# A change to a kernel

A Trainium2 kernel in Tile for eight cores. Each change is traced through the code before it is run; then its result is given, and at the end why.

## The inputs

From the reference program:

~~~python
D_MODEL = 1024
BATCH = 1
SEQ = 1024
DEPTH = 1
DSA_HEADS = D_MODEL // 128
DSA_HEAD_DIM = 64
DSA_LATENT = D_MODEL // 8
IDX_HEADS = 4
IDX_DIM = 32
TOPK_MAX = 256
DIFF_HEADS = D_MODEL // 256
DIFF_QK_DIM = 64
DIFF_V_DIM = 2 * DIFF_QK_DIM
DSA_OUT = DSA_HEADS * DSA_HEAD_DIM
DIFF_OUT = DIFF_HEADS * DIFF_V_DIM
MIX_WIDTH = DSA_OUT + DIFF_OUT
IN_SPLITS = (DSA_HEADS * DSA_HEAD_DIM,
             DSA_LATENT,
             IDX_HEADS * IDX_DIM,
             IDX_DIM,
             IDX_HEADS,
             DIFF_HEADS * 2 * DIFF_QK_DIM,
             DIFF_HEADS * 2 * DIFF_QK_DIM,
             DIFF_HEADS * DIFF_V_DIM)
IN_WIDTH = sum(IN_SPLITS)
Q_BLOCK = 128
N_GROUPS = 4
EXPERTS_PER_GROUP = 8
N_EXPERTS = N_GROUPS * EXPERTS_PER_GROUP
EXPERT_TOPK = 2
D_EXPERT = D_MODEL // 4
EPS = 1e-6
kernel_name = "hybrid_dsa_diffattn_hmoe_block"
_drawn_inputs = setup_float32
def setup_float32(seed: int = 0) -> dict:
    key = jax.random.key(0)
    ks = jax.random.split(key, 26)
    f32 = jnp.float32
    D = D_MODEL
    def nrm(k, shape, std):
        return jax.random.normal(k, shape, f32) * std
    def gain(k, shape):
        return 1.0 + 0.05 * jax.random.normal(k, shape, f32)
    return {
        "x": nrm(ks[0], (BATCH, SEQ, D), 1.0),
        "c": nrm(ks[1], (BATCH, D), 1.0),
        "w_ada": nrm(ks[2], (DEPTH, D, 6 * D), 0.5 * D ** -0.5),
        "b_ada": nrm(ks[3], (DEPTH, 6 * D), 0.02),
        "g_attn": gain(ks[4], (DEPTH, D)),
        "w_in": nrm(ks[5], (DEPTH, D, IN_WIDTH), D ** -0.5),
        "g_kv": gain(ks[6], (DEPTH, DSA_LATENT)),
        "w_uk": nrm(ks[7], (DEPTH, DSA_HEADS, DSA_LATENT, DSA_HEAD_DIM), DSA_LATENT ** -0.5),
        "w_uv": nrm(ks[8], (DEPTH, DSA_HEADS, DSA_LATENT, DSA_HEAD_DIM), DSA_LATENT ** -0.5),
        "lam_q1": nrm(ks[9], (DEPTH, DIFF_QK_DIM), 0.1),
        "lam_k1": nrm(ks[10], (DEPTH, DIFF_QK_DIM), 0.1),
        "lam_q2": nrm(ks[11], (DEPTH, DIFF_QK_DIM), 0.1),
        "lam_k2": nrm(ks[12], (DEPTH, DIFF_QK_DIM), 0.1),
        "g_sub": gain(ks[13], (DEPTH, DIFF_V_DIM)),
        "w_out": nrm(ks[14], (DEPTH, MIX_WIDTH, D), MIX_WIDTH ** -0.5),
        "g_moe": gain(ks[15], (DEPTH, D)),
        "w_group": nrm(ks[16], (DEPTH, D, N_GROUPS), D ** -0.5),
        "b_group": nrm(ks[17], (DEPTH, N_GROUPS), 0.01),
        "w_router": nrm(ks[18], (DEPTH, D, N_EXPERTS), D ** -0.5),
        "b_router": nrm(ks[19], (DEPTH, N_EXPERTS), 0.01),
        "w_gate": nrm(ks[20], (DEPTH, N_EXPERTS, D, D_EXPERT), D ** -0.5),
        "w_up": nrm(ks[21], (DEPTH, N_EXPERTS, D, D_EXPERT), D ** -0.5),
        "w_down": nrm(ks[22], (DEPTH, N_EXPERTS, D_EXPERT, D), D_EXPERT ** -0.5),
        "g_final": gain(ks[23], (D,)),
    }
def setup_float32(seed=0):
    import zlib
    import numpy as np
    out = dict(_drawn_inputs(seed))
    spreads = {}
    factors = {'g_kv': 7.386,
     'lam_q1': 8.0,
     'lam_k1': 8.0,
     'lam_k2': 43.744,
     'g_sub': 5.134,
     'g_moe': 3.457,
     'b_group': 8.0,
     'b_router': 8.0,
     'lam_q2': 8.0}
    for name, (base, spread) in spreads.items():
        noise = np.random.default_rng([zlib.crc32(name.encode()), seed]).standard_normal(out[name].shape)
        drawn = base * np.exp(spread * noise) if base else spread * noise
        out[name] = __import__('jax').numpy.asarray(drawn.astype(out[name].dtype))
    for name, factor in factors.items():
        out[name] = (out[name] * factor).astype(out[name].dtype)
    return out
def setup_inputs():
    return {k: jnp.asarray(v).astype(jnp.bfloat16) for k, v in setup_float32(0).items()}
~~~

## The kernel

This version passes the check below. Parts that the changes do not touch are left out, as marked.

~~~python
import ml_dtypes
import numpy as np
import concourse.bass as bass
import concourse.tile as tile
from concourse import mybir
from concourse.kernels.custom_comms.mesh import (
    tile_mesh_allgather_device,
    tile_mesh_alltoall_device,
)
F32 = mybir.dt.float32
BF = mybir.dt.bfloat16
F16 = mybir.dt.float16
I32 = mybir.dt.int32
ALU = mybir.AluOpType
AF = mybir.ActivationFunctionType
AX = mybir.AxisListType
# ... lines 17 to 22 stand in the diff
    return {
        "c": (None, t),
        "w_ada": (None, t, None),
    }
def dbg(tc, name, ap):
    pass
def kernel(tc, ins, outs):
    nc = tc.nc
    V, S, T, G = nc.vector, nc.scalar, nc.tensor, nc.gpsimd
    out = outs[0]
    pid = nc.sync.partition_id()
    c_qtok = nc.inline_tensor(
        (8 * np.arange(128)[None, :] + np.arange(8)[:, None]).astype(np.float32), name="cst_qtok"
# ... lines 36 to 50 stand in the diff
    cc[:, 256:512] = np.arange(256)[None, :]
    cc[:, 512] = np.arange(128)
    cc[:, 513:521] = 128 * np.arange(8)[None, :] + np.arange(128)[:, None] + 1
    cc[:, 521:529] = np.arange(8)[None, :]
    cc[:, 529:545] = np.repeat(128.0 + 256 * np.arange(4), 4)[None, :]
    cc[:, 545:549] = 128 * np.arange(4)[None, :]
    c_cc = nc.inline_tensor(cc, name="cst_all")
    moe_w = tc.tile_pool(name="moew", bufs=1)
    const = tc.tile_pool(name="const", bufs=1)
    psA = tc.tile_pool(name="psA", bufs=2, space=bass.MemoryType.PSUM)
    psB = tc.tile_pool(name="psB", bufs=4, space=bass.MemoryType.PSUM)
    dr = tc.tile_pool(name="dr", bufs=1, space=bass.MemoryType.DRAM)
    with moe_w as mw, const as cp, psA as pa, psB as pb, dr as dp:
        def big():
            return pa.tile([128, 1024], F32, name="big")
        def one(dt=F32, n=512):
            return pb.tile([128, n], dt, name="one")
        with tc.tile_pool(name="att", bufs=1) as ap_, tc.tile_pool(name="wk", bufs=2) as wk:
            kg_cm = tc.tile_pool(name="kg", bufs=1, side="right")
            kg = kg_cm.__enter__()
            prj_cm = tc.tile_pool(name="prj", bufs=1)
            pj = prj_cm.__enter__()
            ct = cp.tile([128, 1], BF, name="ct")
            nc.sync.dma_start(ct[:], ins["c"][:, :].rearrange("o p -> p o"))
            x = cp.tile([128, 1024], BF, name="x")
            nc.sync.dma_start(
                x[:], ins["x"][0].rearrange("(p r) d -> p r d", r=8)[:, bass.ds(pid, 1), :].rearrange("p o d -> p (o d)")
            )
            cst = cp.tile([128, 660], F32, name="cst")
            nc.scalar.dma_start(cst[:], c_cc[:, :])
            ident = cst[:, 0:128]
            iot = cst[:, 256:512]
            vecs = cp.tile([66, 128], BF, name="vecs")
            nc.scalar.dma_start(vecs[0:48, :], ins["b_ada"][0].rearrange("(j p) -> j p", p=128))
            nc.scalar.dma_start(vecs[48:56, :], ins["g_attn"][0].rearrange("(j p) -> j p", p=128))
# ... lines 86 to 92 stand in the diff
            wsrc = ins["w_in"][0].rearrange("(k p) c -> p k c", p=128)
# ... lines 94 to 103 stand in the diff
            V.memset(onesb[:], 1.0)
            ones16 = cp.tile([128, 128], F16, name="ones16")
            V.memset(ones16[:], 1.0)
            zero16 = cp.tile([128, 128], F16, name="zero16")
            V.memset(zero16[:], 0.0)
            identb = cp.tile([128, 128], BF, name="identb")
            V.tensor_copy(identb[:], ident)
            ident16 = cp.tile([128, 128], F16, name="ident16")
            V.tensor_copy(ident16[:], ident)
            trib = cp.tile([128, 128], BF, name="trib")
# ... lines 114 to 119 stand in the diff
            V.reciprocal(ctf[:, 2:3], ctf[:, 1:2])
            V.tensor_tensor(ctf[:, 3:4], ctf[:, 2:3], ct[:], ALU.mult)
            c2 = wk.tile([128, 2], BF, name="c2")
            V.tensor_copy(c2[:, 0:1], ctf[:, 3:4])
            V.tensor_tensor(c2[:, 1:2], ctf[:, 3:4], c2[:, 0:1], ALU.subtract)
            pm = one()
            for j in range(48):
# ... lines 127 to 151 stand in the diff
            T.transpose(pv[:], vecs[:], identb[0:66, 0:66])
            vT = cp.tile([128, 66], F32, name="vT")
            V.tensor_copy(vT[:], pv[:])
            mod0 = wk.tile([128, 48], F32, name="mod0")
            V.tensor_reduce(mod0[:], modg[:].rearrange("p r j -> p j r"), AX.X, ALU.add)
            mod = cp.tile([128, 48], F32, name="mod")
            V.tensor_tensor(mod[:], mod0[:], vT[:, 0:48], ALU.add)
            A1 = cp.tile([128, 8], F32, name="A1")
            V.scalar_tensor_tensor(A1[:], mod[:, 8:16], 1.0, vT[:, 48:56], ALU.add, ALU.mult)
            A2 = cp.tile([128, 8], F32, name="A2")
            V.scalar_tensor_tensor(A2[:], mod[:, 32:40], 1.0, vT[:, 56:64], ALU.add, ALU.mult)
            gs08 = cp.tile([128, 1], F32, name="gs08")
            V.tensor_scalar(gs08[:], vT[:, 65:66], 0.8, None, ALU.mult)
            def rows(col0, name):
                t = cp.tile([128, 1024], F32, name=name)
                pr = big()
                for j in range(8):
                    dg = wk.tile([128, 128], F32, name="dg")
                    G.tensor_scalar(dg[:], ident, mod[:, col0 + j : col0 + j + 1], None, ALU.mult)
# ... lines 171 to 207 stand in the diff
                for k in range(8):
                    for t in range(2):
                        T.matmul(dst, cols(k), h16[:, t, k, :], start=(n == 0), stop=(n == 15))
                        n += 1
            def split(hi, lo, src):
                S.copy(hi, src)
                V.tensor_tensor(lo, src, hi, ALU.subtract)
            wik4 = pj.tile([128, 8, 4, 32], BF, name="wik4")
            V.tensor_copy(wik4[:], w_in[:, :, 768:800].unsqueeze(2).to_broadcast([128, 8, 4, 32]))
            wiq4 = pj.tile([128, 4, 8, 4, 32], BF, name="wiq4")
            for h in range(4):
                V.tensor_copy(
                    wiq4[:, h], w_in[:, :, 640 + 32 * h : 672 + 32 * h].unsqueeze(2).to_broadcast([128, 8, 4, 32])
                )
            sb1 = kg.tile([128, 384], F16, name="sb1")
            p = one()
            projT(p[:, 0:128], lambda k: wik4[:, k].rearrange("p a b -> p (a b)"))
            S.copy(sb1[:, 0:128], p[:, 0:128])
            for g in (32, 96):
                V.tensor_tensor(sb1[g : g + 32, 0:128], p[g : g + 32, 0:128], sb1[g : g + 32, 0:128], ALU.subtract)
            p = one()
            projT(p[:, 0:128], lambda k: w_in[:, k, 512:640])
            sq = wk.tile([128, 128], F32, name="sq")
            S.square(sq[:], p[:, 0:128])
            p2 = one()
# ... lines 233 to 239 stand in the diff
            K1 = kg.tile([128, 8, 384], F16, name="K1")
            tile_mesh_allgather_device(tc, K1[:], sb1[:], "R p f -> S p R f", replica_groups=GROUPS)
            sb2 = kg.tile([128, 8, 128], F16, name="sb2")
            for f in range(8):
                p = one()
                projT(p[:, 0:128], lambda k: w_in[:, k, 1316 + 128 * f : 1444 + 128 * f])
                S.copy(sb2[:, f, :], p[:, 0:128])
            K2 = kg.tile([128, 8, 1024], F16, name="K2")
# ... lines 248 to 253 stand in the diff
                projT(p[:, 0:128], lambda k: wiq4[:, h, k].rearrange("p a b -> p (a b)"))
                S.copy(iqS[:, h], p[:, 0:128])
                V.tensor_tensor(iqS[64:128, h], p[64:128, 0:128], iqS[64:128, h], ALU.subtract)
            iw = ap_.tile([128, 4], F32, name="iw")
            p = one()
            n = 0
            for k in range(8):
                for t in range(2):
                    T.matmul(p[:, 0:4], h16[:, t, k, :], w_in[:, k, 800:804], start=(n == 0), stop=(n == 15))
                    n += 1
            V.tensor_scalar(iw[:], p[:, 0:4], 0.5 * 32.0**-0.5, None, ALU.mult)
            dq16 = ap_.tile([128, 2, 4, 128], F16, name="dq16")
            fq16 = ap_.tile([128, 4, 128], F16, name="fq16")
            for f in range(4):
                p = one()
                projT(p[:, 0:128], lambda k: w_in[:, k, 128 * f : 128 * (f + 1)])
                split(dq16[:, 0, f], dq16[:, 1, f], p[:, 0:128])
            for f in range(4):
                p = one()
                projT(p[:, 0:128], lambda k: w_in[:, k, 804 + 128 * f : 932 + 128 * f])
                S.copy(fq16[:, f], p[:, 0:128])
            ukT = ap_.tile([128, 4, 128], BF, name="ukT")
            pu = pb.tile([128, 512], BF, name="one")
            for f in range(4):
                T.transpose(
                    pu[:, 128 * f : 128 * (f + 1)], w_uk[:, 2 * f : 2 * f + 2, :].rearrange("p a b -> p (a b)"), identb[:]
                )
            V.tensor_copy(ukT[:].rearrange("p a b -> p (a b)"), pu[:])
            qa = ap_.tile([128, 2, 8, 128], F16, name="qa")
            pq = big()
            for h in range(8):
                b0 = 64 * (h % 2)
                for t in range(2):
                    T.matmul(
# ... lines 288 to 290 left out
                        start=(t == 0),
                        stop=(t == 1),
                    )
            split(qa[:, 0].rearrange("p a b -> p (a b)"), qa[:, 1].rearrange("p a b -> p (a b)"), pq[:])
# ... lines 295 to 317 stand in the diff
            for h in range(4):
                p = big()
                for f in range(2):
                    T.matmul(
                        p[:, 512 * f : 512 * (f + 1)], iqS[:, h, :], IN[:, 512 * f : 512 * (f + 1)], start=True, stop=True
                    )
                rel = a2.tile([128, 1024], F32, name="junk")
                S.activation(rel[:], p[:], AF.Relu)
                if h == 0:
                    V.tensor_scalar(sc[:], rel[:], iw[:, 0:1], None, ALU.mult)
                else:
                    V.scalar_tensor_tensor(sc[:], rel[:], iw[:, h : h + 1], sc[:], ALU.mult, ALU.add)
            dbg(tc, "sc", sc[:])
# ... lines 331 to 365 stand in the diff
            V.max(t8[:], wn[:])
            jj = wk.tile([128, 1], F32, name="jj")
            V.tensor_scalar(jj[:], cnt[:], -1.0, 255.0, ALU.mult, ALU.add)
            oh = wk.tile([128, 8], F32, name="oh")
            V.tensor_scalar(oh[:], cst[:, 521:529], jj[:], None, ALU.is_equal)
            V.tensor_tensor(oh[:], oh[:], t8[:], ALU.mult)
            thr = wk.tile([128, 1], F32, name="thr")
# ... lines 373 to 380 stand in the diff
            Vn = a2.tile([128, 2, 8, 128], F16, name="Vn")
            Fv = a2.tile([128, 8, 4, 128], F16, name="Fv")
            def chunk(t, lo_, kc):
                return t[:, :, lo_ + 16 * kc : lo_ + 16 * kc + 16].rearrange("c r p -> c p r")
            KN = a2.tile([128, 2, 1024], F16, name="KN")
            FN = a2.tile([128, 4, 1024], F16, name="FN")
            for t in range(2):
                V.tensor_copy(
                    KN[:, t].rearrange("c (p r) -> c p r", r=8),
                    K1[:, :, 128 + 128 * t : 256 + 128 * t].rearrange("c r p -> c p r"),
                )
            for t in range(4):
                S.copy(
# ... lines 394 to 396 left out
            for t in range(2):
                pz = pb.tile([128, 8, 128], F16, name="one")
                for kc in range(8):
# ... lines 400 to 406 stand in the diff
                )
                pz = pb.tile([128, 8, 128], F16, name="one")
                for kc in range(8):
                    T.transpose(pz[:, kc, :], fvn[:, 128 * kc : 128 * kc + 128], ident16[:])
                V.tensor_copy(Fv[:, :, h, :], pz[:])
            kg_cm.__exit__(None, None, None)
            wo_cm = tc.tile_pool(name="wo", bufs=1, side="right")
            wo = wo_cm.__enter__()
            w_out = wo.tile([128, 8, 1024], BF, name="w_out")
            nc.sync.dma_start(w_out[:], ins["w_out"][0].rearrange("(k p) c -> p k c", p=128))
            def attention(kind):
                dsa = kind == 0
                mask = mneg if dsa else cbb
                M = wk.tile([128, 8], F32, name="M")
                for i in range(8):
                    p = big()
                    m0 = 64 * (i // 4)
# ... lines 424 to 430 stand in the diff
                            T.matmul(
                                o,
                                fq16[m0 : m0 + 64, i % 4, :],
                                FN[m0 : m0 + 64, i % 4, 512 * f : 512 * f + 512],
                                start=False,
# ... lines 436 to 453 stand in the diff
                    p = big()
# ... lines 455 to 467 stand in the diff
                                    o[:, i - 4 * g, :],
# ... lines 469 to 483 stand in the diff
                        p[:].rearrange("k (g c) -> k g c", g=2)[:, :, 0 : 4 * n],
                        AF.Exp,
                        scale=0.125,
                    )
                    for g in range(2):
# ... lines 489 to 498 stand in the diff
                                T.matmul(
# ... lines 500 to 517 stand in the diff
                        for t in range(2):
                            T.matmul(
                                po[b0 : b0 + 64, 128 * (h // 2) : 128 * (h // 2) + 128],
                                w_uv[:, h, :],
                                ol[:, t, 512 * (h % 2) + 128 * (h // 2) : 512 * (h % 2) + 128 * (h // 2) + 128],
                                start=(t == 0),
                                stop=(t == 1),
                                skip_group_check=True,
                            )
                    split(
# ... lines 528 to 534 stand in the diff
                    S.square(sqd[:], av[:].rearrange("p a b -> p (a b)"))
                    ps = one()
# ... lines 537 to 543 stand in the diff
                    )
                    split(
                        oT[:, 0, 4:8].rearrange("p a b -> p (a b)"), oT[:, 1, 4:8].rearrange("p a b -> p (a b)"), on[:]
                    )
# ... lines 548 to 555 stand in the diff
                for t in range(2):
                    for f in range(2):
                        T.matmul(
# ... lines 559 to 564 left out
            x2 = cp.tile([128, 1024], F32, name="x2")
            V.tensor_tensor(x2[:], po[:], ga[:], ALU.mult)
            V.tensor_tensor(x2[:], x2[:], x[:], ALU.add)
            dbg(tc, "x2", x2[:])
            r2 = rstd_of(x2[:], "b")
            xn2 = a2.tile([128, 1024], F32, name="xn")
            V.tensor_scalar(xn2[:], x2[:], r2[:], None, ALU.mult)
            pt = big()
            for j in range(8):
                T.transpose(pt[:, 128 * j : 128 * (j + 1)], xn2[:, 128 * j : 128 * (j + 1)], ident)
            h2T = a2.tile([128, 8, 128], F32, name="hT")
            for j in range(8):
                V.tensor_scalar(
                    h2T[:, j, :],
                    pt[:, 128 * j : 128 * (j + 1)],
                    A2[:, j : j + 1],
                    mod[:, 24 + j : 25 + j],
# ... lines 582 to 584 left out
            h2Tb = a2.tile([128, 8, 128], BF, name="h2Tb")
            S.copy(h2Tb[:], h2T[:])
            pl = one()
            for k in range(8):
                T.matmul(pl[:, 0:36], h2T[:, k, :], wr[:, k, :], start=(k == 0), stop=(k == 7))
            ph = pb.tile([128, 1024], BF, name="one")
            for k in range(8):
                T.transpose(ph[:, 128 * k : 128 * k + 128], h2Tb[:, k, :], identb[:])
            h2b = cp.tile([128, 1024], BF, name="h2b")
            V.tensor_copy(h2b[:], ph[:])
            h2d = dp.tile([1024, 1024], BF, name="h2d")
            tile_mesh_allgather_device(tc, h2d[:], h2b[:], "R p d -> S (R p) d", replica_groups=GROUPS)
            lg = wk.tile([128, 36], F32, name="lg")
            V.tensor_tensor(lg[:], pl[:, 0:36], rb[:], ALU.add)
            dbg(tc, "lg", lg[:])
            gmx = wk.tile([128, 4], F32, name="gmx")
            V.tensor_reduce(gmx[:, 0:1], lg[:, 0:4], AX.X, ALU.max)
            V.tensor_scalar(gmx[:, 1:2], gmx[:, 0:1], -1.0, None, ALU.mult)
            ge4 = wk.tile([128, 4], F32, name="ge4")
            S.activation(ge4[:], lg[:, 0:4], AF.Exp, bias=gmx[:, 1:2])
            V.tensor_reduce(gmx[:, 2:3], ge4[:], AX.X, ALU.add)
            V.reciprocal(gmx[:, 3:4], gmx[:, 2:3])
# ... lines 607 to 609 left out
            V.tensor_tensor(
                em[:],
                lg[:, 4:36].rearrange("p (g e) -> p g e", g=4),
                gn[:].unsqueeze(2).to_broadcast([128, 4, 8]),
# ... lines 614 to 619 left out
            V.tensor_tensor(dv[:, 0:1], e8[:, 1:2], e8[:, 0:1], ALU.subtract)
            S.activation(dv[:, 1:2], dv[:, 0:1], AF.Exp)
            V.tensor_scalar(dv[:, 2:3], dv[:, 1:2], 1.0, None, ALU.add)
            V.reciprocal(dv[:, 3:4], dv[:, 2:3])
            w12 = cp.tile([128, 2], F32, name="w12")
# ... lines 625 to 631 left out
            V.tensor_scalar(gt[:], iot[:, 0:32], i8f[:, 0:1], None, ALU.is_equal)
            V.scalar_tensor_tensor(gt[:], iot[:, 0:32], i8f[:, 1:2], gt[:], ALU.is_equal, ALU.add)
# ... lines 634 to 636 left out
            ge = cp.tile([128, 8, 4], F32, name="ge")
            s7 = wk.tile([128, 2], mybir.dt.uint32, name="s7")
            V.tensor_scalar(s7[:], i8[:, 0:2], 7, None, ALU.bitwise_and)
            yix = cp.tile([128, 2], I32, name="yix")
# ... lines 641 to 644 left out
        with tc.tile_pool(name="moe", bufs=1) as mo, tc.tile_pool(name="mk", bufs=2) as mk:
# ... lines 646 to 648 left out
            pp = one()
            T.matmul(pp[:, 0:32], trib[:], mb[:], start=True, stop=True)
            T.matmul(pp[:, 32:64], onesb[:], mb[:], start=True, stop=True)
            tokid = mo.tile([128, 8], F16, name="tokid")
# ... lines 653 to 659 left out
            def slots(name, off):
                s4 = mo.tile([128, 8, 4], F32, name=name + "4")
                V.tensor_tensor(
                    s4[:],
                    rank[:].rearrange("p (r e) -> p r e", e=4),
                    off.unsqueeze(1).to_broadcast([128, 8, 4]),
# ... lines 666 to 669 left out
                V.tensor_reduce(s1[:], s4[:], AX.X, ALU.add)
# ... lines 671 to 674 left out
            V.tensor_reduce(first[:], lt[:].rearrange("p (r e) -> p r e", e=4), AX.X, ALU.add)
            any_ = mo.tile([128, 8], F32, name="any_")
            V.tensor_reduce(any_[:], ge[:], AX.X, ALU.add)
# ... lines 678 to 681 left out
            io16 = mo.tile([128, 512], F16, name="io16")
            V.tensor_copy(io16[:, 0:256], iot)
            V.tensor_scalar(io16[:, 256:512], iot, 256.0, None, ALU.add)
            def perm(slot, w):
                PM = mk.tile([128, 8, w], F16, name="PM")
                for r in range(8):
                    V.tensor_scalar(PM[:, r, :], io16[:, 0:w], slot[:, r : r + 1], None, ALU.is_equal)
# ... lines 689 to 725 left out
                    px = pb.tile([128, 8, 128], BF, name="one")
# ... lines 727 to 830 left out
            junk = mo.tile([128, 1024], F32, name="junk3")
            ss = mo.tile([128, 2], F32, name="ss3")
# ... lines 833 to 840 left out
~~~

## The check

Each version is built for the chip and then run in the instruction-level simulator with its race detector on. The run must end, and the outputs must be finite and agree with the reference within bounds. A version can fail by a data race, a semaphore race, a deadlock, NaN or inf, wrong values, a read of memory that it has not written, or a refusal by the build. The simulator fills memory that was never written with NaN and refuses most reads of bytes that still belong to an earlier tile. Tile gives a tile its slot at its first write; tiles of one tag take their slots in the order in which the code first writes them, while other ready work may be reordered; a deadlock over slots is found when the kernel is built.

## Change 1, to the kernel above

~~~diff
--- before.py
+++ after.py
@@ -17,6 +17,7 @@
 GROUPS = [list(range(8))]
 EPS = 1e-6
 NB = 14
+NC_ = 9
 NEG = -1e30
 def input_shard_spec():
     t = ("core_a", "core_b", "hbm")
@@ -36,15 +37,15 @@
     )
     kt = np.broadcast_to(np.arange(1024, dtype=np.float16)[None, :], (128, 1024))
     c_kt = nc.inline_tensor(np.ascontiguousarray(kt), name="cst_ktok")
-    aln = np.zeros((2, 1024), np.float32)
-    aln[0] = 8 * (np.arange(1024) // 8)
-    aln[1] = np.arange(1024) % 8
-    c_aln = nc.inline_tensor(aln.astype(ml_dtypes.bfloat16), name="cst_aln")
-    sl = np.zeros((2, 16, 128), np.float32)
+    al = np.zeros((40, 5120), np.float32)
+    al[0, 0:1024] = 8 * (np.arange(1024) // 8)
+    al[1, 0:1024] = np.arange(1024) % 8
+    al[32:40, 0:1024] = 1.0
     for i in range(8):
-        sl[:, i] = 8.0 * 2.0 ** -(2 * (i % 4) + i // 4 + 1)
-        sl[:, 8 + i] = 8.0 * 2.0 ** (-2.0 * (i % 4 + 1))
-    c_sl = nc.inline_tensor(sl.reshape(2, 2048).astype(ml_dtypes.bfloat16), name="cst_slopes")
+        al[0:2, 1024 + 128 * i : 1152 + 128 * i] = 8.0 * 2.0 ** -(2 * (i % 4) + i // 4 + 1)
+        al[0:2, 2048 + 128 * i : 2176 + 128 * i] = 8.0 * 2.0 ** (-2.0 * (i % 4 + 1))
+        al[32 + i, 3072 + 128 * i : 3200 + 128 * i] = 1.0
+    c_al = nc.inline_tensor(al[:, 0:4096].astype(ml_dtypes.bfloat16), name="cst_alibi")
     cc = np.zeros((128, 660), np.float32)
     cc[:, 0:128] = np.eye(128)
     cc[:, 128:256] = np.triu(np.ones((128, 128)), 1)
@@ -86,7 +87,10 @@
             nc.scalar.dma_start(vecs[56:64, :], ins["g_moe"][0].rearrange("(j p) -> j p", p=128))
             nc.scalar.dma_start(vecs[64:65, :], ins["g_kv"][:, :])
             nc.scalar.dma_start(vecs[65:66, :], ins["g_sub"][:, :])
-            wa = pj.tile([128, 6144], BF, name="wa")
+            ktok = ap_.tile([128, 1024], F16, name="ktok")
+            wg = mw.tile([128, 4, 8, 512], BF, name="wg")
+            wd = mw.tile([128, 4, 2, 1024], BF, name="wd")
+            wa = wg[:, 0:2].rearrange("p a b c -> p (a b c)")[:, 0:6144]
             for i in range(3):
                 nc.sync.dma_start(wa[:, 2048 * i : 2048 * (i + 1)], ins["w_ada"][0][:, 2048 * i : 2048 * (i + 1)])
             w_in = pj.tile([128, 8, 2340], BF, name="w_in")
@@ -94,10 +98,8 @@
             nc.sync.dma_start(w_in[:, :, 512:804], wsrc[:, :, 512:804])
             qtok = cp.tile([128, 1], F32, name="qtok")
             nc.sync.dma_start(qtok[:], c_qtok[bass.ds(pid, 1), :].rearrange("o p -> p o"))
-            alk = ap_.tile([2, 1024], BF, name="alk")
-            nc.scalar.dma_start(alk[:], c_aln[:, :])
-            slp = ap_.tile([2, 16, 128], BF, name="slp")
-            nc.scalar.dma_start(slp[:].rearrange("a b c -> a (b c)"), c_sl[:, :])
+            alk = ap_.tile([40, 4096], BF, name="alk")
+            nc.scalar.dma_start(alk[:], c_al[:, :])
             ones32 = cp.tile([128, 128], F32, name="ones32")
             V.memset(ones32[:], 1.0)
             onesb = cp.tile([128, 128], BF, name="onesb")
@@ -114,6 +116,20 @@
             V.tensor_copy(trib[:], cst[:, 128:256])
             ident4 = ap_.tile([128, 4, 128], BF, name="ident4")
             V.tensor_copy(ident4[:], identb[:].unsqueeze(1).to_broadcast([128, 4, 128]))
+            def rstd_of(src, name):
+                junk = (pj if name == "a" else a2).tile([128, 1024], BF if name == "a" else F32, name="junk")
+                ss = wk.tile([128, 1], F32, name="ss_" + name)
+                S.activation(junk[:], src, AF.Square, accum_out=ss[:])
+                r = wk.tile([128, 1], F32, name="rs_" + name)
+                V.tensor_scalar(r[:], ss[:], 1.0 / 1024, EPS, ALU.mult, ALU.add)
+                S.sqrt(r[:], r[:]); V.reciprocal(r[:], r[:])
+                return r
+            r1 = rstd_of(x[:], "a")
+            xn = pj.tile([128, 1024], F32, name="xn")
+            V.tensor_scalar(xn[:], x[:], r1[:], None, ALU.mult)
+            pt = big()
+            for j in range(8):
+                T.transpose(pt[:, 128 * j : 128 * (j + 1)], xn[:, 128 * j : 128 * (j + 1)], ident)
             ctf = wk.tile([128, 4], F32, name="ctf")
             S.activation(ctf[:, 0:1], ct[:], AF.Exp, scale=-1.0)
             V.tensor_scalar(ctf[:, 1:2], ctf[:, 0:1], 1.0, None, ALU.add)
@@ -127,25 +143,6 @@
                 T.matmul(pm[:, 2 * j : 2 * j + 2], wa[:, 128 * j : 128 * (j + 1)], c2[:], start=True, stop=True)
             modp = wk.tile([128, 48], F32, name="modp")
             V.tensor_reduce(modp[:], pm[:, 0:96].rearrange("p (j t) -> p j t", t=2), AX.X, ALU.add)
-            hold = wk.tile([128, 1], F32, name="hold")
-            S.copy(hold[:], modp[:, 0:1])
-            for a, b in ((1316, 1828), (1828, 2340), (0, 512), (804, 1316)):
-                nc.scalar.dma_start(w_in[:, :, a:b], wsrc[:, :, a:b])
-            w_uk = ap_.tile([128, 8, 64], BF, name="w_uk")
-            nc.scalar.dma_start(w_uk[:], ins["w_uk"][0].rearrange("h c d -> c h d"))
-            w_uv = ap_.tile([128, 8, 64], BF, name="w_uv")
-            nc.scalar.dma_start(w_uv[:], ins["w_uv"][0].rearrange("h c d -> c h d"))
-            lamv = ap_.tile([128, 4, 64], BF, name="lamv")
-            for i, n in enumerate(("lam_q1", "lam_k1", "lam_q2", "lam_k2")):
-                nc.scalar.dma_start(lamv[:, i, :], ins[n][0].partition_broadcast(128))
-            gfin = cp.tile([128, 1024], BF, name="gfin")
-            nc.scalar.dma_start(gfin[:], ins["g_final"][:].partition_broadcast(128))
-            rb = cp.tile([128, 36], BF, name="rb")
-            nc.scalar.dma_start(rb[:, 0:4], ins["b_group"][0].partition_broadcast(128))
-            nc.scalar.dma_start(rb[:, 4:36], ins["b_router"][0].partition_broadcast(128))
-            wrb = cp.tile([128, 8, 36], BF, name="wrb")
-            nc.scalar.dma_start(wrb[:, :, 0:4], ins["w_group"][0].rearrange("(k p) c -> p k c", p=128))
-            nc.scalar.dma_start(wrb[:, :, 4:36], ins["w_router"][0].rearrange("(k p) c -> p k c", p=128))
             modg = ap_.tile([128, 8, 48], F32, name="modg")
             tile_mesh_allgather_device(tc, modg[:], modp[:], "R p f -> S p R f", replica_groups=GROUPS)
             pv = pb.tile([128, 66], BF, name="one")
@@ -171,37 +168,21 @@
                     T.matmul(pr[:, 128 * j : 128 * (j + 1)], ones32[:], dg[:], start=True, stop=True)
                 S.copy(t[:], pr[:])
                 return t
-            lamt = wk.tile([128, 2, 64], F32, name="lamt")
-            V.tensor_tensor(lamt[:], lamv[:, 0:4:2, :], lamv[:, 1:4:2, :], ALU.mult)
-            lams = wk.tile([128, 2], F32, name="lams")
-            V.tensor_reduce(lams[:], lamt[:], AX.X, ALU.add)
-            lame = wk.tile([128, 2], F32, name="lame")
-            S.activation(lame[:], lams[:], AF.Exp)
-            nlam = cp.tile([128, 1], F32, name="nlam")
-            V.tensor_tensor(nlam[:], lame[:, 1:2], lame[:, 0:1], ALU.subtract)
-            V.tensor_scalar(nlam[:], nlam[:], -(0.8 - 0.6), None, ALU.add)
-            def rstd_of(src, name):
-                junk = (pj if name == "a" else a2).tile([128, 1024], BF if name == "a" else F32, name="junk")
-                ss = wk.tile([128, 1], F32, name="ss_" + name)
-                S.activation(junk[:], src, AF.Square, accum_out=ss[:])
-                r = wk.tile([128, 1], F32, name="rs_" + name)
-                V.tensor_scalar(r[:], ss[:], 1.0 / 1024, EPS, ALU.mult, ALU.add)
-                S.sqrt(r[:], r[:]); V.reciprocal(r[:], r[:])
-                return r
-            r1 = rstd_of(x[:], "a")
-            xn = pj.tile([128, 1024], F32, name="xn")
-            V.tensor_scalar(xn[:], x[:], r1[:], None, ALU.mult)
-            pt = big()
+            for i, (a, b) in enumerate(((1316, 1828), (1828, 2340), (0, 512), (804, 1316))):
+                V.tensor_copy(w_in[:, 0, a : a + 1], mod[:, i : i + 1])
+                nc.sync.dma_start(w_in[:, :, a:b], wsrc[:, :, a:b])
+            hT = pj.tile([128, 8, 128], F32, name="hT")
+            h16 = pj.tile([128, 2, 8, 128], F16, name="h16")
             for j in range(8):
-                T.transpose(pt[:, 128 * j : 128 * (j + 1)], xn[:, 128 * j : 128 * (j + 1)], ident)
-            hT = pj.tile([128, 8, 128], F32, name="hT")
-            for j in range(8):
-                V.tensor_scalar(
-                    hT[:, j, :], pt[:, 128 * j : 128 * (j + 1)], A1[:, j : j + 1], mod[:, j : j + 1], ALU.mult, ALU.add
-                )
-            h16 = pj.tile([128, 2, 8, 128], F16, name="h16")
-            V.tensor_copy(h16[:, 0], hT[:])
-            V.tensor_tensor(h16[:, 1], hT[:], h16[:, 0], ALU.subtract)
+                pj_ = pt[:, 128 * j : 128 * (j + 1)]
+                S.activation(
+                    h16[:, 0, j, :], pj_, AF.Identity, bias=mod[:, j : j + 1], scale=A1[:, j : j + 1]
+                )
+                V.tensor_scalar(hT[:, j, :], pj_, A1[:, j : j + 1], mod[:, j : j + 1], ALU.mult, ALU.add)
+                if j % 4 == 3:
+                    V.tensor_tensor(
+                        h16[:, 1, j - 3 : j + 1], hT[:, j - 3 : j + 1], h16[:, 0, j - 3 : j + 1], ALU.subtract
+                    )
             dbg(tc, "hT", hT[:])
             def projT(dst, cols):
                 n = 0
@@ -233,7 +214,8 @@
             T.matmul(p2[:, 0:128], ones32[:], sq[:], start=True, stop=True)
             rl = wk.tile([128, 128], F32, name="rl")
             V.tensor_scalar(rl[:], p2[:, 0:128], 1.0 / 128, EPS, ALU.mult, ALU.add)
-            S.sqrt(rl[:], rl[:]); V.reciprocal(rl[:], rl[:])
+            S.sqrt(rl[:], rl[:])
+            V.reciprocal(rl[:], rl[:])
             dl = wk.tile([128, 128], F32, name="dl")
             V.scalar_tensor_tensor(dl[:], p[:, 0:128], vT[:, 64:65], rl[:], ALU.mult, ALU.mult)
             split(sb1[:, 128:256], sb1[:, 256:384], dl[:])
@@ -248,6 +230,27 @@
             tile_mesh_allgather_device(
                 tc, K2[:], sb2[:].rearrange("p a b -> p (a b)"), "R p f -> S p R f", replica_groups=GROUPS
             )
+            V.tensor_copy(wg[:, 0, 0, 0:1], sb1[:, 0:1])
+            w_uk = ap_.tile([128, 8, 64], BF, name="w_uk")
+            nc.sync.dma_start(w_uk[:], ins["w_uk"][0].rearrange("h c d -> c h d"))
+            w_uv = ap_.tile([128, 8, 64], BF, name="w_uv")
+            nc.sync.dma_start(w_uv[:], ins["w_uv"][0].rearrange("h c d -> c h d"))
+            lamv = ap_.tile([128, 4, 64], BF, name="lamv")
+            for i, n in enumerate(("lam_q1", "lam_k1", "lam_q2", "lam_k2")):
+                nc.sync.dma_start(lamv[:, i, :], ins[n][0].partition_broadcast(128))
+            gfin = cp.tile([128, 1024], BF, name="gfin")
+            nc.sync.dma_start(gfin[:], ins["g_final"][:].partition_broadcast(128))
+            rb = cp.tile([128, 36], BF, name="rb")
+            nc.sync.dma_start(rb[:, 0:4], ins["b_group"][0].partition_broadcast(128))
+            nc.sync.dma_start(rb[:, 4:36], ins["b_router"][0].partition_broadcast(128))
+            wrb = cp.tile([128, 8, 36], BF, name="wrb")
+            nc.sync.dma_start(wrb[:, :, 0:4], ins["w_group"][0].rearrange("(k p) c -> p k c", p=128))
+            nc.sync.dma_start(wrb[:, :, 4:36], ins["w_router"][0].rearrange("(k p) c -> p k c", p=128))
+            nc.sync.dma_start(ktok[:], c_kt[:, :])
+            for e in range(4):
+                for dst, n in ((wg[:, e, :, 0:256], "w_gate"), (wg[:, e, :, 256:512], "w_up"), (wd[:, e], "w_down")):
+                    src = ins[n][0].rearrange("(g s) (k p) c -> p g s k c", s=8, p=128)
+                    nc.sync.dma_start(dst, src[:, e, bass.ds(pid, 1), :, :].rearrange("p o k c -> p (o k) c"))
             iqS = ap_.tile([128, 4, 128], F16, name="iqS")
             for h in range(4):
                 p = one()
@@ -295,23 +298,30 @@
             prj_cm.__exit__(None, None, None)
             at2_cm = tc.tile_pool(name="at2", bufs=1)
             a2 = at2_cm.__enter__()
-            ktok = a2.tile([128, 1024], F16, name="ktok")
-            nc.sync.dma_start(ktok[:], c_kt[:, :])
             wr = cp.tile([128, 8, 36], F32, name="wr")
             G.tensor_copy(wr[:], wrb[:])
-            wg = mw.tile([128, 4, 8, 512], BF, name="wg")
-            wd = mw.tile([128, 4, 2, 1024], BF, name="wd")
-            for e in range(4):
-                for dst, n in ((wg[:, e, :, 0:256], "w_gate"), (wg[:, e, :, 256:512], "w_up"), (wd[:, e], "w_down")):
-                    src = ins[n][0].rearrange("(g s) (k p) c -> p g s k c", s=8, p=128)
-                    nc.sync.dma_start(dst, src[:, e, bass.ds(pid, 1), :, :].rearrange("p o k c -> p (o k) c"))
-            zt_ = a2.tile([128, 1024], BF, name="cj")
-            V.memset(zt_[:], 0.0)
+            zt_ = a2.tile([128, 2048], BF, name="oln")
+            G.memset(zt_[:, 0:1024], 0.0)
+            ga = rows(16, "ga")
+            gm = rows(40, "gm")
+            lamt = wk.tile([128, 2, 64], F32, name="lamt")
+            V.tensor_tensor(lamt[:], lamv[:, 0:4:2, :], lamv[:, 1:4:2, :], ALU.mult)
+            lams = wk.tile([128, 2], F32, name="lams")
+            V.tensor_reduce(lams[:], lamt[:], AX.X, ALU.add)
+            lame = wk.tile([128, 2], F32, name="lame")
+            S.activation(lame[:], lams[:], AF.Exp)
+            nlam = cp.tile([128, 1], F32, name="nlam")
+            V.tensor_tensor(nlam[:], lame[:, 1:2], lame[:, 0:1], ALU.subtract)
+            V.tensor_scalar(nlam[:], nlam[:], -(0.8 - 0.6), None, ALU.add)
             yb = dp.tile([1024, 1024], BF, name="yb")
             for r in range(8):
-                nc.sync.dma_start(yb[128 * r : 128 * r + 128, :], zt_[:])
+                nc.sync.dma_start(yb[128 * r : 128 * r + 128, :], zt_[:, 0:1024])
             cbb = a2.tile([128, 1024], BF, name="cbb")
             V.tensor_scalar(cbb[:], ktok[:], qtok[:], NEG, ALU.is_gt, ALU.mult)
+            c16 = a2.tile([128, 1024], F16, name="c16")
+            V.tensor_scalar(c16[:], ktok[:], qtok[:], -30000.0, ALU.is_gt, ALU.mult)
+            kz = a2.tile([128, 1024], F16, name="kz")
+            G.tensor_scalar(kz[:], ktok[:], -1.0 / 2048, None, ALU.mult)
             IN = a2.tile([128, 1024], F16, name="IN")
             V.tensor_copy(IN[:].rearrange("c (p r) -> c p r", r=8), K1[:, :, 0:128].rearrange("c r p -> c p r"))
             sc = a2.tile([128, 1024], F32, name="sc")
@@ -331,35 +341,35 @@
             D = wk.tile([128, 1], F32, name="D")
             V.tensor_reduce(D[:], sc[:], AX.X, ALU.max, apply_absolute_value=True)
             V.tensor_scalar(D[:], D[:], 1e-20, None, ALU.max)
-            sg = a2.tile([128, 1024], F32, name="junk")
+            rD = wk.tile([128, 1], F32, name="rD")
+            V.reciprocal(rD[:], D[:])
+            sg = a2.tile([128, 1024], F16, name="IN")
             S.sign(sg[:], sc[:])
-            V.scalar_tensor_tensor(sc[:], sg[:], D[:], sc[:], ALU.mult, ALU.add)
-            zt = a2.tile([128, 1024], F32, name="junk")
-            nD = wk.tile([128, 1], F32, name="nD")
-            V.tensor_scalar(nD[:], D[:], -1.0 / 2048, None, ALU.mult)
-            V.scalar_tensor_tensor(zt[:], sc[:], 0.0, ktok[:], ALU.is_equal, ALU.mult)
-            V.scalar_tensor_tensor(sc[:], zt[:], nD[:], sc[:], ALU.mult, ALU.add)
-            V.tensor_tensor(sc[:], sc[:], cbb[:], ALU.add)
+            sgc = a2.tile([128, 1024], F16, name="sgc")
+            G.tensor_tensor(sgc[:], sg[:], c16[:], ALU.add)
+            zt = a2.tile([128, 1024], F32, name="zt")
+            V.scalar_tensor_tensor(zt[:], sc[:], 0.0, kz[:], ALU.is_equal, ALU.mult)
+            V.tensor_tensor(zt[:], zt[:], sgc[:], ALU.add)
+            V.scalar_tensor_tensor(sc[:], sc[:], rD[:], zt[:], ALU.mult, ALU.add)
+            s16 = a2.tile([128, 1024], F16, name="c16")
+            S.copy(s16[:], sc[:])
             th = wk.tile([128, 1], F32, name="th")
             V.memset(th[:], 0.0)
             cnt = wk.tile([128, 1], F32, name="cnt")
             gg = wk.tile([128, 1], F32, name="gg")
-            cj = a2.tile([128, 1024], BF, name="cj")
-            st = wk.tile([128, NB + 1], F32, name="st")
-            st2 = wk.tile([128, NB + 1], F32, name="st2")
-            for i in range(NB + 1):
-                V.tensor_scalar(st[:, i : i + 1], D[:], 2.01 / 2 ** (i + 1), None, ALU.mult)
-            V.tensor_scalar(st2[:], st[:], 2.0, None, ALU.mult)
+            cj = a2.tile([128, 1024], F16, name="cj")
+            st = 2.01
             for i in range(NB):
-                V.tensor_scalar(cj[:], sc[:], th[:], 0.0, ALU.is_ge, ALU.add, accum_out=cnt[:])
-                V.tensor_scalar(gg[:], cnt[:], 255.5, st2[:, i : i + 1], ALU.is_ge, ALU.mult)
-                V.scalar_tensor_tensor(th[:], th[:], st[:, i : i + 1], gg[:], ALU.subtract, ALU.add)
+                st = st / 2 + (2.0**-11 if i == NC_ else 0.0)
+                V.tensor_scalar(cj[:], (s16 if i < NC_ else sc)[:], th[:], 0.0, ALU.is_ge, ALU.add, accum_out=cnt[:])
+                V.tensor_scalar(gg[:], cnt[:], 255.5, 2 * st, ALU.is_ge, ALU.mult)
+                V.scalar_tensor_tensor(th[:], gg[:], -st, th[:], ALU.add, ALU.add)
             hi = wk.tile([128, 1], F32, name="hi")
             lo = wk.tile([128, 1], F32, name="lo")
-            V.tensor_tensor(hi[:], th[:], st2[:, NB : NB + 1], ALU.add)
-            V.tensor_tensor(lo[:], th[:], st2[:, NB : NB + 1], ALU.subtract)
+            V.tensor_scalar(hi[:], th[:], st, None, ALU.add)
+            V.tensor_scalar(lo[:], th[:], -st, None, ALU.add)
             V.tensor_scalar(cj[:], sc[:], hi[:], 0.0, ALU.is_ge, ALU.add, accum_out=cnt[:])
-            wn = a2.tile([128, 1024], F32, name="junk")
+            wn = a2.tile([128, 1024], F32, name="zt")
             V.tensor_scalar(wn[:], sc[:], hi[:], -1e31, ALU.is_ge, ALU.mult)
             V.tensor_tensor(wn[:], wn[:], sc[:], ALU.add)
             t8 = wk.tile([128, 8], F32, name="t8")
@@ -373,8 +383,8 @@
             V.tensor_reduce(thr[:], oh[:], AX.X, ALU.add)
             V.tensor_scalar(jj[:], jj[:], 7.5, lo[:], ALU.is_gt, ALU.mult)
             V.tensor_tensor(thr[:], thr[:], jj[:], ALU.add)
-            V.memset(thr[0:32, :], -1e29)
-            mneg = a2.tile([128, 1024], BF, name="mneg")
+            V.memset(thr[0:32, :], -3.0)
+            mneg = a2.tile([128, 1024], BF, name="sgc")
             V.tensor_scalar(mneg[:], sc[:], thr[:], NEG, ALU.is_lt, ALU.mult)
             dbg(tc, "mneg", mneg[:])
             oT = ap_.tile([128, 2, 8, 128], F16, name="oT")
@@ -400,7 +410,7 @@
                     T.transpose(pz[:, kc, :], KN[:, t, 128 * kc : 128 * kc + 128], ident16[:])
                 V.tensor_copy(Vn[:, t], pz[:])
             for h in range(4):
-                fvn = a2.tile([128, 1024], F16, name="cj")
+                fvn = wk.tile([128, 1024], F16, name="fvn")
                 S.copy(
                     fvn[:].rearrange("c (p r) -> c p r", r=8),
                     K2[:, :, 512 + 128 * h : 640 + 128 * h].rearrange("c r p -> c p r"),
@@ -424,7 +434,7 @@
                     for f in range(2):
                         o = p[:, 512 * f : 512 * (f + 1)]
                         T.matmul(o, identb[:], mask[:, 512 * f : 512 * (f + 1)], start=True, stop=False)
-                        T.matmul(o, slp[:, 8 * kind + i, :], alk[:, 512 * f : 512 * (f + 1)], start=False, stop=False)
+                        T.matmul(o, alk[0:2, 1024 + 1024 * kind + 128 * i : 1152 + 1024 * kind + 128 * i], alk[0:2, 512 * f : 512 * (f + 1)], start=False, stop=False)
                         if dsa:
                             T.matmul(o, qa[:, 0, i, :], KN[:, 0, 512 * f : 512 * f + 512], start=False, stop=True)
                         else:
@@ -436,18 +446,23 @@
                                 stop=True,
                             )
                     V.tensor_reduce(M[:, i : i + 1], p[:], AX.X, ALU.max)
-                Mn = wk.tile([128, 8], BF, name="Mn")
-                V.tensor_scalar(Mn[:], M[:], -1.0, None, ALU.mult)
-                dM = a2.tile([128, 8, 128], BF, name="dM")
+                Mn = wk.tile([128, 40], BF, name="Mn")
+                G.memset(Mn[:, 0:32], 0.0)
+                V.tensor_scalar(Mn[:, 32:40], M[:], -1.0, None, ALU.mult)
+                pz = pb.tile([40, 128], BF, name="one")
+                T.transpose(pz[:], Mn[:], identb[:])
+                R0 = 1024 + 1024 * kind
+                R = alk[:, R0 : R0 + 1024].rearrange("p (h q) -> p h q", h=8)
                 V.tensor_tensor(
-                    dM[:],
-                    identb[:].unsqueeze(1).to_broadcast([128, 8, 128]),
-                    Mn[:].unsqueeze(2).to_broadcast([128, 8, 128]),
+                    R[32:40],
+                    pz[32:40].unsqueeze(1).to_broadcast([8, 8, 128]),
+                    alk[32:40, 3072:4096].rearrange("p (h q) -> p h q", h=8),
                     ALU.mult,
                 )
+                oln = a2.tile([128, 8, 128], F32, name="oln")
                 o2 = [one(), one()]
                 d2 = [one(), one()]
-                for kc in range(7, -1, -1):
+                for kc in range(8):
                     n = 128 - 16 * kc
                     q0 = 16 * kc
                     ks = slice(128 * kc, 128 * kc + 128)
@@ -455,13 +470,21 @@
                     for g in range(2):
                         o = p[:, 512 * g : 512 * g + 4 * n].rearrange("k (h q) -> k h q", h=4)
                         hs = slice(4 * g, 4 * g + 4)
-                        T.matmul(o, mask[:, ks], ident4[:, :, q0:], start=True, stop=False)
-                        T.matmul(o, onesb[:], dM[:, hs, q0:], start=False, stop=False)
+                        T.matmul(o, alk[:, ks], R[:, hs, q0:], start=True, stop=False)
                         if dsa:
                             T.matmul(o, KN[:, 0, ks], qa[:, 0, hs, q0:], start=False, stop=False)
                             T.matmul(o, KN[:, 0, ks], qa[:, 1, hs, q0:], start=False, stop=False)
                             T.matmul(o, KN[:, 1, ks], qa[:, 0, hs, q0:], start=False, stop=False)
+                            T.matmul(o, mask[:, ks], ident4[:, :, q0:], start=False, stop=True)
                         else:
+                            T.matmul(
+                                o[:, :, 0:16],
+                                mask[:, ks],
+                                ident4[:, :, q0 : q0 + 16],
+                                start=False,
+                                stop=False,
+                                skip_group_check=True,
+                            )
                             for i in range(4 * g, 4 * g + 4):
                                 m0 = 64 * (i // 4)
                                 T.matmul(
@@ -469,15 +492,9 @@
                                     FN[m0 : m0 + 64, i % 4, ks],
                                     fq16[m0 : m0 + 64, i % 4, q0:],
                                     start=False,
-                                    stop=False,
+                                    stop=(i % 4 == 3),
+                                    skip_group_check=True,
                                 )
-                        T.matmul(
-                            o,
-                            alk[:, ks],
-                            slp[:, 8 * kind + 4 * g : 8 * kind + 4 * g + 4, q0:],
-                            start=False,
-                            stop=True,
-                        )
                     pT = wk.tile([128, 8 * n], F16, name="pT")
                     S.activation(
                         pT[:].rearrange("k (g c) -> k g c", g=2),
@@ -489,10 +506,10 @@
                         rh = pT[:, 4 * n * g : 4 * n * (g + 1)].rearrange("k (h q) -> k h q", h=4)
                         od = o2[g][:].rearrange("k (h q) -> k h q", h=4)[:, :, q0:]
                         dd = d2[g][:].rearrange("k (h q) -> k h q", h=4)[:, :, q0:]
-                        last = kc == 0
-                        T.matmul(dd, ones16[:], rh, start=(kc == 7), stop=last, skip_group_check=True)
+                        last = kc == 7
+                        T.matmul(dd, ones16[:], rh, start=(kc == 0), stop=last, skip_group_check=True)
                         if dsa:
-                            T.matmul(od, Vn[:, 0, kc, :], rh, start=(kc == 7), stop=False, skip_group_check=True)
+                            T.matmul(od, Vn[:, 0, kc, :], rh, start=(kc == 0), stop=False, skip_group_check=True)
                             T.matmul(od, Vn[:, 1, kc, :], rh, start=False, stop=last, skip_group_check=True)
                         else:
                             for h in range(4):
@@ -500,18 +517,24 @@
                                     od[:, h, :],
                                     Fv[:, kc, h, :],
                                     rh[:, h, :],
-                                    start=(kc == 7 and h == 0),
+                                    start=(kc == 0 and h == 0),
                                     stop=last,
                                     skip_group_check=True,
                                 )
-                oln = a2.tile([128, 1024], F32, name="oln")
-                for g in range(2):
-                    rd = wo.tile([128, 512], F32, name="rd")
-                    V.reciprocal(rd[:], d2[g][:])
-                    V.tensor_tensor(oln[:, 512 * g : 512 * g + 512], o2[g][:], rd[:], ALU.mult)
+                    if kc % 2:
+                        for g in range(2):
+                            qs = slice(q0 - 16, q0 + 16)
+                            rd = wo.tile([128, 4, 32], F32, name="rd%d" % g)
+                            V.reciprocal(rd[:], d2[g][:].rearrange("k (h q) -> k h q", h=4)[:, :, qs])
+                            V.tensor_tensor(
+                                oln[:, 4 * g : 4 * g + 4, qs],
+                                o2[g][:].rearrange("k (h q) -> k h q", h=4)[:, :, qs],
+                                rd[:],
+                                ALU.mult,
+                            )
                 if dsa:
-                    ol = a2.tile([128, 2, 1024], F16, name="ol")
-                    split(ol[:, 0], ol[:, 1], oln[:])
+                    ol = a2.tile([128, 2, 1024], F16, name="hT")
+                    split(ol[:, 0], ol[:, 1], oln[:].rearrange("p a b -> p (a b)"))
                     po = one()
                     for h in range(8):
                         b0 = 64 * (h % 2)
@@ -528,7 +551,7 @@
                         oT[:, 0, 0:4].rearrange("p a b -> p (a b)"), oT[:, 1, 0:4].rearrange("p a b -> p (a b)"), po[:]
                     )
                 else:
-                    ov = oln[:].rearrange("e (m h q) -> e m h q", h=4, m=2)
+                    ov = oln[:].rearrange("e (m h) q -> e m h q", h=4, m=2)
                     av = wo.tile([128, 4, 128], F32, name="av")
                     V.scalar_tensor_tensor(av[:], ov[:, 1], nlam[:], ov[:, 0], ALU.mult, ALU.add)
                     sqd = wo.tile([128, 512], F32, name="sqd")
@@ -537,7 +560,8 @@
                     T.matmul(ps[:], ones32[:], sqd[:], start=True, stop=True)
                     rs = wo.tile([128, 512], F32, name="rs")
                     V.tensor_scalar(rs[:], ps[:], 1.0 / 128, EPS, ALU.mult, ALU.add)
-                    S.sqrt(rs[:], rs[:]); V.reciprocal(rs[:], rs[:])
+                    S.sqrt(rs[:], rs[:])
+                    V.reciprocal(rs[:], rs[:])
                     on = wo.tile([128, 512], F32, name="on")
                     V.scalar_tensor_tensor(
                         on[:], av[:].rearrange("p a b -> p (a b)"), gs08[:], rs[:], ALU.mult, ALU.mult
@@ -548,8 +572,6 @@
             attention(1)
             attention(0)
             dbg(tc, "oT", oT[:].rearrange("p a b c -> p (a b c)"))
-            ga = rows(16, "ga")
-            gm = rows(40, "gm")
             po = big()
             n = 0
             for k in range(8):
~~~

### Trace

1. The diff, in order.
 - `NC_ = 9` is added; `c_aln` and `c_sl` become one `c_al` of [40, 4096].
 - `ktok` moves to `ap_`; `wg` and `wd` are made early, and `wa` becomes a view of `wg`.
 - `alk` is [40, 4096]; `slp` goes.
 - `rstd_of`, `xn` and the `pt` transposes move up; `hold` goes.
 - `w_in` loads move to sync behind copies of `mod`; `h16[:, 0]` comes from ScalarE.
 - The other weight loads follow the K2 gather, with a copy into `wg` first.
 - `ga`, `gm` and the lambda block move around the start of `a2`.
 - Selection works on scores divided by D, with float16 for nine trips; tags `IN`, `c16`, `zt`, `sgc`, `oln`, `hT` are reused.
 - Attention puts `-M` in `alk[32:40]`, runs `kc` upward and normalises after odd `kc`.

2. The constant. Rows 0 and 1 hold positions in columns 0:1024, then slopes for kind 0 in 1024:2048 and kind 1 in 2048:3072. For i=7 the selector is row 39, columns 3968:4096, the last that are sent. Rows 2 to 31 are zeros from DRAM, so a K=40 matmul reads no unwritten byte.

3. Is `wa` safe inside `wg`? `wg[:, 0:2]` is 2·8·512 = 8192 elements and the view takes 6144, contiguous. Three DMAs fill 0:2048 to 4096:6144; the 48 column matmuls read it up to 128·47+128 = 6144. Later `V.tensor_copy(wg[:, 0, 0, 0:1], sb1[:, 0:1])` and the expert DMAs write the same tile. They carry write-after-read dependencies on those matmuls. The expert DMAs rewrite the stub column. Closed.

4. `w_in`. Columns 512:804 load early and serve `wik4`, `wiq4`, 512:640 and 800:804. The four other ranges get a one-column copy of `mod` and then a DMA over it, a tracked write-after-write. The first reader, `projT` at 1316, follows in the code. `w_uk`, `lamv`, `rb`, `wrb`, `gfin` are all loaded before their printed readers; `lamt` moved below `lamv`.

5. Does the early `pt` strand a `big` slot? `psA` has two. `pt` is held until the eight `h16` and `hT` reads. The next printed `big()` is `pq`, since `rows` is called only after the `prj` exit. ScalarE and VectorE both read `pt`; two engines on one bank are serialised within the tensor. `AF.Identity` with `scale=A1`, `bias=mod` is the same affine, and the low part is taken from the stored high part, so the sum is preserved.

6. Space at the `a2` stage, in bytes per partition.
 - `moew`: 32768 + 16384 = 49152.
 - const, printed names: about 26100.
 - `att`: 1536+2048+8192+1024+1024+1024+512+1024+32+2048+1024+1024+4096+4096 = 28704.
 - `wk`: about 8500 per slot with `pT` and `fvn`, twice 17000.
 - right side: `kg` 768+6144+2048+16384 = 25344, or `wo` 16384+1024+8192 = 25600.
 - `a2`: `oln` 4096, `cbb`, `c16`, `kz`, `IN` 8192, `sc`, `junk` 8192, `sgc` 2048, `zt` 4096, `cj` 2048, `Vn` 4096, `Fv` 8192, `KN` 4096, `FN` 8192, `hT`, `xn` 8192, `h2Tb` 2048 = 63488.
 
 The sum is near 210000. The Trainium skill's SBUF page leaves 224 − 16 KiB, about 208 KiB. The margin is about 3 KB with small left-out tiles estimated, so it fits, narrowly. The earlier stage has `prj` at 37440+2048+8192+2048+3·4096 = 62016, smaller than `a2`.

7. Reused tags, one slot each. `IN` is read by four heads' matmuls before `sg` is written. `c16` is last read in `sgc`; `s16` follows. `zt` is consumed by `sc` before `wn`. `sgc` is consumed before `mneg`. `zt_` (4096 bytes) feeds the `yb` DMAs before `oln`. `ol` under `hT` is read before `h2T`. No old tile is read after a new one's first write, so no cycle forms.

8. Are the scores still ordered? New `sc` is sc/D + sign + causal, with −k/2048 for zeros. Causal entries stay in −2..2; masked ones lie near −30000, finite in float16. Rows 0 to 31 are tokens below 256; threshold −3 keeps every causal key and drops the masked ones.

9. The search. Trip 0: st 1.005. Trip 8: 2.01/512 = 0.003926. Float16 rounding in 1..2 is at most 2^-11 = 0.000488. Trip 9: 0.001963+0.000488 = 0.002451; the remaining steps with the final bracket add to 0.004902, above 0.003926+0.000488 = 0.004414. Trip 13 ends at 0.000153, and `hi`, `lo` use it; the old bracket was 2.01/2^14 = 0.000123. The bracket covers the boundary, and eight candidates are ample unless more than eight scores crowd 0.0003; tied zeros sit 0.00049 apart.

10. The max row. `Mn` is fully written: 0:32 by GpSimd, 32:40 by VectorE. `pz` is BF like its input, [40, 128]; row 32+h is −M of head h. The multiply has PSUM and SBUF inputs and an SBUF output, all starting at partition 32, with one PSUM input as the skill's PSUM page requires. `R[32+i, h, q]` is −M only for i=h, and `alk[32:40, 0:1024]` is one, so the K=40 matmul gives alibi − M. The QK pass reads `alk[0:2]` only; kinds use disjoint columns.

11. Causality for kind 1. Query q is token 8q+pid. At chunk kc, columns q0 to q0+15 are tokens 128kc to 128kc+127; later columns pass every key there. Masking 16 columns suffices. For kc=7, n=16, the slice is whole.

12. Accumulation upward. kc=0 has n=128 and `start=True`, so the whole bank is written; for kind 1, head 0 clears and heads 1 to 3 overwrite clear bits. kc=1 adds to 16:128. After kc=1, queries 0:32 get no more terms; kc=3 finishes 32:64; kc=7 finishes 96:128. All of `oln` is written. VectorE reads a bank the next matmul writes, but the same-bank pair is ordered, and the skill's PSUM page allows a synchronised mid-group read. Slots: `pz` is released after `R`, then `d2`, `o2` fill four.

13. Does kind 1's stop flag on head 3 alone matter? On the chip, per the skill, `last_mm` does nothing. The partial matmuls carry `skip_group_check=True`; the opening one does not. The printed lines do not show it being refused, so this remains a risk, not a finding.

14. Weighing: the riskiest new access is the read of `o2` and `d2` in an unfinished accumulation, closed by the bank dependency and the finished columns. Space is tight and the group check unproved. No certain fault was found; a pass is forecast.

Verdict before the run: it passes the check (chance of passing: 77 in 100).

### Result

The version failed with a data race.

~~~text
concourse.bass_interp.WorkerRaceCondition: Worker process crashed during simulation: 1 (exit code 1), 2 (exit code 1), 4 (exit code 1), 5 (exit code 1), 6 (exit code 1), 7 (exit code 1), 8 (exit code 1)
Worker 1 raised bass_rust.PsumBankConflict: PSUM bank conflict (core 0): PE WRITE(big_1167) and the earlier PE WRITE(big_1167) both use PSUM bank 1, partitions 0-31, and nothing orders them: the earlier instruction is PE instruction #1123 and engine PE is only synchronized with PE instructions through #1109. PSUM collision: two Tensor Engine matmuls from different row tiles (stationary operands at SBUF partitions 0 and 64, tiling mode 64x128) write the same PSUM bank quadrant (partitions 0-127 and 0-127) without ordering. The PE array runs different row tiles of one tiling mode concurrently; o [cut]
Prior Instruction I-1174 :  PE Matmult out=[dt.float32@big_1167_set+512:[[1024, 128], [1, 512]]] in=[dt.bfloat16@alk_144_set+2560:[[4096, 40], [1, 512]], dt.bfloat16@alk_144_set:[[4096, 40], [1, 128]]] start_tensor_calc=True stop_tensor_calc=False tile_size=(64, 128) tile_position=(0, 0) ldweights=False  layer=timed_kernel
Current Instruction I-1176 :  PE Matmult out=[dt.float32@big_1167_set+512:[[1024, 128], [1, 128]]] in=[dt.float16@fq16_633_set+32768:[[512, 64], [1, 128]], dt.float16@FN_1010_set+262144:[[4096, 64], [1, 128]]] start_tensor_calc=False stop_tensor_calc=False tile_size=(64, 128) tile_position=(64, 0) ldweights=False  layer=timed_kernel
Prior Instruction Traceback:
File "kernel.py", line 572, in kernel
attention(1)
File "kernel.py", line 473, in attention
T.matmul(o, alk[:, ks], R[:, hs, q0:], start=True, stop=False)
~~~

## Why change 1 failed

Another version passed the same check. Against the failing version (the hunks that bear on the fault; one other is left out):

~~~diff
--- before.py
+++ after.py
@@ -98,8 +98,9 @@
             nc.sync.dma_start(w_in[:, :, 512:804], wsrc[:, :, 512:804])
             qtok = cp.tile([128, 1], F32, name="qtok")
             nc.sync.dma_start(qtok[:], c_qtok[bass.ds(pid, 1), :].rearrange("o p -> p o"))
-            alk = ap_.tile([40, 4096], BF, name="alk")
-            nc.scalar.dma_start(alk[:], c_al[:, :])
+            alk = ap_.tile([128, 4096], BF, name="alk")
+            G.memset(alk[:], 0.0)
+            nc.scalar.dma_start(alk[0:40, :], c_al[:, :])
             ones32 = cp.tile([128, 128], F32, name="ones32")
             V.memset(ones32[:], 1.0)
             onesb = cp.tile([128, 128], BF, name="onesb")
@@ -470,13 +471,22 @@
                     for g in range(2):
                         o = p[:, 512 * g : 512 * g + 4 * n].rearrange("k (h q) -> k h q", h=4)
                         hs = slice(4 * g, 4 * g + 4)
-                        T.matmul(o, alk[:, ks], R[:, hs, q0:], start=True, stop=False)
                         if dsa:
-                            T.matmul(o, KN[:, 0, ks], qa[:, 0, hs, q0:], start=False, stop=False)
+                            T.matmul(o, KN[:, 0, ks], qa[:, 0, hs, q0:], start=True, stop=False)
                             T.matmul(o, KN[:, 0, ks], qa[:, 1, hs, q0:], start=False, stop=False)
                             T.matmul(o, KN[:, 1, ks], qa[:, 0, hs, q0:], start=False, stop=False)
-                            T.matmul(o, mask[:, ks], ident4[:, :, q0:], start=False, stop=True)
+                            T.matmul(o, mask[:, ks], ident4[:, :, q0:], start=False, stop=False)
                         else:
+                            for i in range(4 * g, 4 * g + 4):
+                                m0 = 64 * (i // 4)
+                                T.matmul(
+                                    o[:, i - 4 * g, :],
+                                    FN[m0 : m0 + 64, i % 4, ks],
+                                    fq16[m0 : m0 + 64, i % 4, q0:],
+                                    start=(i % 4 == 0),
+                                    stop=False,
+                                    skip_group_check=True,
+                                )
                             T.matmul(
                                 o[:, :, 0:16],
                                 mask[:, ks],
@@ -485,16 +495,7 @@
                                 stop=False,
                                 skip_group_check=True,
                             )
-                            for i in range(4 * g, 4 * g + 4):
-                                m0 = 64 * (i // 4)
-                                T.matmul(
-                                    o[:, i - 4 * g, :],
-                                    FN[m0 : m0 + 64, i % 4, ks],
-                                    fq16[m0 : m0 + 64, i % 4, q0:],
-                                    start=False,
-                                    stop=(i % 4 == 3),
-                                    skip_group_check=True,
-                                )
+                        T.matmul(o, alk[:, ks], R[:, hs, q0:], start=False, stop=True, skip_group_check=not dsa)
                     pT = wk.tile([128, 8 * n], F16, name="pT")
                     S.activation(
                         pT[:].rearrange("k (g c) -> k g c", g=2),
~~~

The message pairs I-1174 and I-1176, both PE writes to bank 1 of `big_1167`, in `attention(1)`. I-1174 is `T.matmul(o, alk[:, ks], R[:, hs, q0:], start=True, stop=False)`: its moving offset 2560 = 1024 + 1024·1 + 512, so kind 1, g=1, and its stationary operand is the first chunk, kc=0. `alk` has 40 partitions, so the matmul takes tile size (64, 128) at (0, 0). I-1176 is head i=4: m0=64, `fq16` offset 32768 = 64·512, tile (64, 128) at (64, 0). These are two row tiles of one mode on one bank.

The rule comes from the message, and the Trainium skill's PSUM page agrees: different row tiles may not write one bank at once, and software must order them. Likely the one id between is the full-height mask matmul; the checker did not accept it as ordering.

The repair allocates `alk` with 128 partitions, zero beyond the constants, so `alk[:, ks]` uses all rows. Row-tiled FN writes go first, then the mask, then `alk`. Within each g only one row tile remains, so the pair is removed, not silenced.

On a chip that page reports error 1004 for such overlap, but whether a full-height matmul between prevents it is not settled here, so harm is unclear; not run.

The trace in hindsight. Step 10 stopped short: its arithmetic holds, but it followed `R[:, hs, q0:]` for values only and said the "K=40 matmul gives alibi − M", without asking which rows of the array 40 partitions occupy or which row tile the neighbours in the same bank use. Step 2 likewise treated K=40 as a matter of unwritten bytes, and step 13 looked at the very matmuls for their stop flags. The printed `alk = ap_.tile([40, 4096], ...)` beside `FN[m0 : m0 + 64, i % 4, ks]` with m0=64 for i from 4 to 7 showed it; g=0 and kind 0 do not meet it. Step 14 then ranked the read of `o2` and `d2` as the riskiest new access and forecast a pass, which was false.

The old kernel also put K=2 and m0=64 matmuls in one bank. Likely the two-row operand takes a smaller tiling mode, while K=40 joins the 64-row mode; its −M term used full-height `onesb`.

Step 6 is not at fault: its `att` terms do sum to 28704, and the build did accept the space.

To carry over. When a change alters the contraction height of a matmul in a shared PSUM bank, work out its row tile and mode and compare them with every other matmul writing that bank, especially operands starting at partition 64.
